# A change to a kernel

A Trainium2 kernel in Tile for eight cores. Each change is traced through the code before it is run; then its result is given, and at the end why.

## The inputs

From the reference program:

~~~python
D_MODEL = 1024
BATCH = 1
SEQ = 4096
DEPTH = 1
CHUNK = 64
EPS = 1e-6
D_MIX = D_MODEL
A_WIDTH = D_MIX // 4
A_HEADS = 4
A_HEAD_DIM = A_WIDTH // A_HEADS
SGU_BLOCK = 128
B_WIDTH = D_MIX // 4
POOL_WINDOWS = (2, 4, 8, 16)
B_GROUPS = len(POOL_WINDOWS)
B_GROUP_DIM = B_WIDTH // B_GROUPS
C_WIDTH = D_MIX - A_WIDTH - B_WIDTH
C_HEADS = 8
C_HEAD_DIM = C_WIDTH // C_HEADS
CONV_WIDTH = 4
LRU_C = 8.0
SPLIT_SIZES = (A_WIDTH, A_WIDTH, A_WIDTH, B_WIDTH, B_WIDTH, C_WIDTH, C_WIDTH)
D_IN = sum(SPLIT_SIZES)
SPLIT_POINTS = tuple(int(v) for v in np.cumsum(SPLIT_SIZES)[:-1])
kernel_name = 'hybrid_sgu_pool_rglru_parallel_heads'
_drawn_inputs = setup_float32
def setup_float32(seed: int = 0) -> dict:
    key = jax.random.key(0)
    ks = jax.random.split(key, 20)
    f32 = jnp.float32
    x = jax.random.normal(ks[0], (BATCH, SEQ, D_MODEL), f32)
    norm_g = 1.0 + 0.1 * jax.random.normal(ks[1], (DEPTH, D_MODEL), f32)
    w_in = jax.random.normal(ks[2], (DEPTH, D_MODEL, D_IN), f32) * D_MODEL ** -0.5
    sgu_norm_g = 1.0 + 0.1 * jax.random.normal(ks[3], (DEPTH, A_WIDTH), f32)
    sgu_w = jax.random.normal(ks[4], (DEPTH, A_HEADS, SGU_BLOCK, SGU_BLOCK), f32) * SGU_BLOCK ** -0.5
    sgu_b = 1.0 + 0.1 * jax.random.normal(ks[5], (DEPTH, A_HEADS, SGU_BLOCK), f32)
    pool_w = jax.random.normal(ks[6], (DEPTH, B_GROUPS, B_GROUP_DIM, B_GROUP_DIM), f32) * B_GROUP_DIM ** -0.5
    pool_b = 0.02 * jax.random.normal(ks[7], (DEPTH, B_WIDTH), f32)
    pool_scale = 1.0 + 0.1 * jax.random.normal(ks[8], (DEPTH, B_WIDTH), f32)
    conv_w = jax.random.normal(ks[9], (DEPTH, CONV_WIDTH, C_WIDTH), f32) * CONV_WIDTH ** -0.5
    conv_b = 0.02 * jax.random.normal(ks[10], (DEPTH, C_WIDTH), f32)
    lru_wa = jax.random.normal(ks[11], (DEPTH, C_HEADS, C_HEAD_DIM, C_HEAD_DIM), f32) * C_HEAD_DIM ** -0.5
    lru_ba = 0.02 * jax.random.normal(ks[12], (DEPTH, C_WIDTH), f32)
    lru_wx = jax.random.normal(ks[13], (DEPTH, C_HEADS, C_HEAD_DIM, C_HEAD_DIM), f32) * C_HEAD_DIM ** -0.5
    lru_bx = 0.02 * jax.random.normal(ks[14], (DEPTH, C_WIDTH), f32)
    u = jax.random.uniform(ks[15], (DEPTH, C_WIDTH), f32, 0.9, 0.999)
    a0 = u ** (1.0 / LRU_C)
    lru_lambda = jnp.log(a0) - jnp.log1p(-a0)
    branch_norm_g = 1.0 + 0.1 * jax.random.normal(ks[16], (DEPTH, D_MIX), f32)
    w_out = jax.random.normal(ks[17], (DEPTH, D_MIX, D_MODEL), f32) * D_MIX ** -0.5
    final_g = 1.0 + 0.1 * jax.random.normal(ks[18], (D_MODEL,), f32)
    return {'x': x, 'norm_g': norm_g, 'w_in': w_in, 'sgu_norm_g': sgu_norm_g, 'sgu_w': sgu_w,
            'sgu_b': sgu_b, 'pool_w': pool_w, 'pool_b': pool_b, 'pool_scale': pool_scale,
            'conv_w': conv_w, 'conv_b': conv_b, 'lru_wa': lru_wa, 'lru_ba': lru_ba,
            'lru_wx': lru_wx, 'lru_bx': lru_bx, 'lru_lambda': lru_lambda,
            'branch_norm_g': branch_norm_g, 'w_out': w_out, 'final_g': final_g}
def setup_float32(seed=0):
    import zlib
    import numpy as np
    out = dict(_drawn_inputs(seed))
    spreads = {}
    factors = {'sgu_norm_g': 12.946, 'sgu_b': 10.163, 'pool_b': 7.492, 'lru_ba': 29.703, 'lru_bx': 26.156}
    for name, (base, spread) in spreads.items():
        noise = np.random.default_rng([zlib.crc32(name.encode()), seed]).standard_normal(out[name].shape)
        drawn = base * np.exp(spread * noise) if base else spread * noise
        out[name] = __import__('jax').numpy.asarray(drawn.astype(out[name].dtype))
    for name, factor in factors.items():
        out[name] = (out[name] * factor).astype(out[name].dtype)
    return out
def setup_inputs():
    return {k: jnp.asarray(v).astype(jnp.bfloat16) for k, v in setup_float32(0).items()}
~~~

## The kernel

This version passes the check below. Lines that stand in the diff are not repeated here, as marked.

~~~python
from contextlib import ExitStack
import ml_dtypes
import numpy as np
import concourse.bass as bass
from concourse import mybir
from concourse.libnrt import ArmIdentity, fabric_of
BF = mybir.dt.bfloat16
F32 = mybir.dt.float32
ET = mybir.EngineType
ALU = mybir.AluOpType
AF = mybir.ActivationFunctionType
ARMS = [ArmIdentity(k, n=128) for k in range(128)]
EPS = 1e-6
N = 512
H = 16
def input_shard_spec():
    return {}
def _mask(src, dst):
    return fabric_of("TRN2").reachable_engines(src.pa.rid, src.pa.pnc // 2, dst.pa.rid, dst.pa.pnc // 2)
def _core(arm, rank):
    want = arm.logical - arm.logical % 8 + rank
    return next(a for a in ARMS if a.logical == want)
def _const_blob():
    c = np.zeros((128, 512), np.float32)
    c[:, 0:128] = np.eye(128)
    for h in range(4):
        c[h, 128 + h * 64:192 + h * 64] = 1
    c[:, 384:512] = 1
    return c.astype(ml_dtypes.bfloat16)
def _rank_table():
    t = np.zeros((8, 128, 52), np.float32)
    wins = (2, 4, 8, 16)
    for r in range(8):
        t[r, :, 0:8] = (np.arange(8) < r)[None, :]
        t[r, :, 8:16] = (np.arange(8) >= r)[None, :]
        for j in range(2):
            for s in range(2):
                w = wins[2 * j + s]
                cnt = np.minimum(np.arange(16) + 1, w) if r == 0 else np.full(16, w)
                t[r, s * 64:(s + 1) * 64, 16 + j * 16:32 + j * 16] = w / cnt
                t[r, s * 64:(s + 1) * 64, 49 + j] = 1.0 / w
        t[r, :, 48] = float(r > 0)
    return t
def kernel(tc, ins, outs):
    nc = tc.nc
    out = outs[0]
    V, S, G, P = nc.vector, nc.scalar, nc.gpsimd, nc.tensor
    x = ins["x"][0]
    blob_d = nc.inline_tensor(_const_blob(), name="blobc")
    tab_d = nc.inline_tensor(_rank_table(), name="rankt")
    with (
        tc.sbuf_pool(name="keep", bufs=1) as kp,
        tc.sbuf_pool(name="mid", bufs=2) as mk,
        tc.psum_pool(name="pc", bufs=4) as pcp,
        tc.psum_pool(name="pf", bufs=3) as pfp,
        tc.psum_pool(name="psm", bufs=1) as psm,
        ExitStack() as es,
    ):
        early = ExitStack()
        ek = early.enter_context(tc.sbuf_pool(name="early", bufs=1))
        Gt = [kp.tile([128, 7, 1024], BF, name=f"G{t}") for t in range(4)]
        ex_in = kp.tile([128, 8], F32, name="ex_in")
        ex = kp.tile([128, 8, 8], F32, name="ex")
        def pc(shape=None, dt=F32):
# ... lines 65 to 77 stand in the diff
            epst = kp.tile([128, 2], F32, name="epst")
            V.memset(epst[:], EPS)
            mhalf = kp.tile([128, 8], F32, name="mhalf")
            V.memset(mhalf[:], -0.5)
# ... lines 82 to 88 stand in the diff
                o0 = 0
                for c0, c1 in cols:
# ... lines 91 to 97 stand in the diff
            def blockdiag(eng, name, n):
                w = kp.tile([128, n, 128], BF, name="bd" + name)
                V.memset(w[:], 0.0)
                src = ins[name][0].rearrange("(e two) i o -> two i e o", two=2)
                eng.dma_start(out=w[0:64, :, 0:64], in_=src[0])
# ... lines 103 to 136 stand in the diff
            pbr = kp.tile([1, 256], BF, name="pbr")
            G.dma_start(out=pbr[:], in_=ins["pool_b"][0:1, :])
# ... lines 139 to 219 stand in the diff
            V.tensor_tensor(sp[:, 3], sp[:, 3], sp[:, 2], ALU.mult)
            V.scalar_tensor_tensor(sp[:, 3], sp[:, 0], 0.0, sp[:, 3], ALU.max, ALU.add)
            nk2 = kp.tile([128, 4], F32, name="nk2")
            pk4 = kp.tile([128, 4], F32, name="pk4")
# ... lines 224 to 374 stand in the diff
                V.tensor_tensor(hp[:], ex[:, :, 4:8], mb, ALU.mult)
# ... lines 376 to 413 stand in the diff
                    rank = arm.logical % 8
                    if rank == 0:
                        tot = sum(bin(_mask(_core(arm, r), arm)).count("1") for r in range(1, 8))
                        nc.sync.dma_start(out=ov[t][:, 0, :], in_=o[:])
                        cc.wait_inc(cc.sems[t], tot, acquire=[Gt[t][:]])
                        nc.sync.dma_start(out=ov[t][:, 1:8, :], in_=Gt[t][:])
                    else:
# ... lines 421 to 434 stand in the diff
~~~

## The check

Each version is built for the chip and then run in the instruction-level simulator with its race detector on. The run must end, and the outputs must be finite and agree with the reference within bounds. A version can fail by a data race, a semaphore race, a deadlock, NaN or inf, wrong values, a read of memory that it has not written, or a refusal by the build. The simulator fills memory that was never written with NaN and refuses most reads of bytes that still belong to an earlier tile. Tile gives a tile its slot at its first write; tiles of one tag take their slots in the order in which the code first writes them, while other ready work may be reordered; a deadlock over slots is found when the kernel is built.

## Change 1, to the kernel above

~~~diff
--- before.py
+++ after.py
@@ -65,13 +65,9 @@
             return pcp.tile(shape or [128, N], dt, name="c")
         def pf(shape=None, dt=F32):
             return pfp.tile(shape or [128, N], dt, name="f")
-        def after(later, earlier):
-            tc.add_manual_dep(later.ins, earlier.ins.name,
-                              mybir.DependencyInfo(mybir.DependencyClass.NoSync, mybir.DependencyReason.DATA),
-                              reason="order")
         with tc.collective(
             replica_groups=[list(range(8))], shared_outs=[ex[:]] + [g[:] for g in Gt], sems=5
-        ) as cc:
+        ) as cc, tc.manual_schedule(engines={ET.PE, ET.Activation, ET.DVE, ET.Pool}):
             pid = nc.sync.partition_id()
             warm = kp.tile([128, N], BF, name="warm")
             V.memset(warm[:], 0.0)
@@ -82,7 +78,8 @@
             xt = [kp.tile([128, 1024], BF, name=f"x{t}") for t in range(4)]
             xh = ek.tile([16, 1024], BF, name="xh")
             blob = kp.tile([128, 512], BF, name="blob")
-            vr = kp.tile([52, 128], BF, name="vr")
+            vra = kp.tile([28, 128], BF, name="vra")
+            vrb = kp.tile([20, 128], BF, name="vrb")
             win_r = ins["w_in"][0].rearrange("(k p) e -> p k e", p=128)
             def wcols(eng, nm, *cols):
                 w = kp.tile([128, 8, sum(c1 - c0 for c0, c1 in cols)], BF, name="w" + nm)
@@ -91,7 +88,7 @@
                     eng.dma_start(out=w[:, :, o0:o0 + c1 - c0], in_=win_r[:, :, c0:c1])
                     o0 += c1 - c0
                 return w
-            def row(eng, name, r0, n):
+            def row(eng, vr, name, r0, n):
                 a = ins[name][0]
                 a = a.rearrange("(r c) -> r c", c=128) if len(a.shape) == 1 else a.rearrange("k (r c) -> (k r) c", c=128)
                 eng.dma_start(out=vr[r0:r0 + n, :], in_=a)
@@ -103,34 +100,34 @@
                 eng.dma_start(out=w[64:128, :, 64:128], in_=src[1])
                 return w
             S.dma_start(out=blob[:], in_=blob_d[:, :])
-            row(S, "norm_g", 0, 8)
-            row(S, "conv_w", 36, 16)
-            row(S, "conv_b", 8, 4)
-            for t in range(4):
+            row(S, vra, "norm_g", 0, 8)
+            row(S, vra, "conv_w", 12, 16)
+            row(S, vra, "conv_b", 8, 4)
+            wcx = [wcols(S, "cx0", (1280, 1536))]
+            S.activation(epst[:, 1:2], epst[:, 0:1], AF.Sqrt)
+            for t in range(2):
                 nc.sync.dma_start(out=xt[t][:], in_=x[bass.ds(pid * 512 + t * 128, 128), :])
-                if t < 2:
-                    w = wcols(S if t == 0 else nc.sync, f"cx{t}", (1280 + 256 * t, 1536 + 256 * t))
-                    wcx = [w] if t == 0 else wcx + [w]
             nc.sync.dma_start(out=xh[:], in_=x[bass.ds(((pid + 7) % 8) * 512 + 496, 16), :])
-            S.activation(epst[:, 1:2], epst[:, 0:1], AF.Sqrt)
-            row(G, "lru_lambda", 20, 4)
-            row(G, "lru_ba", 12, 4)
-            row(G, "lru_bx", 16, 4)
-            row(G, "branch_norm_g", 24, 8)
-            V.memset(vr[32:36, :], 0.0)
             tab = kp.tile([128, 52], F32, name="tab")
             nc.sync.dma_start(out=tab[:], in_=tab_d[bass.ds(pid, 1), :, :].rearrange("o p c -> (o p) c"))
+            for t in range(2, 4):
+                nc.sync.dma_start(out=xt[t][:], in_=x[bass.ds(pid * 512 + t * 128, 128), :])
+            wcx.append(wcols(nc.sync, "cx1", (1536, 1792)))
+            row(G, vrb, "lru_lambda", 0, 4)
+            row(G, vrb, "lru_ba", 4, 4)
+            row(G, vrb, "lru_bx", 8, 4)
+            row(G, vrb, "branch_norm_g", 12, 8)
             ident, ones = blob[:, 0:128], blob[:, 384:512]
             wa = blockdiag(nc.sync, "lru_wa", 4)
             wx = blockdiag(nc.sync, "lru_wx", 4)
             wbx = wcols(nc.sync, "bx", (768, 1024))
             wuv = wcols(nc.sync, "uv", (0, 512))
             wz = wcols(nc.sync, "z", (512, 768), (1024, 1280))
-            wcz = wcols(nc.sync, "cz", (1792, 2304))
             wout = kp.tile([128, 8, 1024], BF, name="wout")
             wo_r = ins["w_out"][0].rearrange("(k p) d -> p k d", p=128)
             nc.sync.dma_start(out=wout[:, 0:4, :], in_=wo_r[:, 0:4, :])
             nc.sync.dma_start(out=wout[:, 4:8, :], in_=wo_r[:, 4:8, :])
+            wcz = wcols(nc.sync, "cz", (1792, 2304))
             wpool = blockdiag(G, "pool_w", 2)
             ps_bc = kp.tile([128, 256], BF, name="ps_bc")
             G.dma_start(out=ps_bc[:], in_=ins["pool_scale"][0:1, :].to_broadcast([128, 256]))
@@ -139,81 +136,106 @@
             ws = kp.tile([128, 4, 128], BF, name="ws")
             G.dma_start(out=ws[:], in_=ins["sgu_w"][0].rearrange("h i j -> i h j"))
             sgb = kp.tile([4, 128], BF, name="sgb")
-            G.dma_start(out=sgb[:], in_=ins["sgu_b"][0])
             sg_bc = kp.tile([128, 256], BF, name="sg_bc")
-            G.dma_start(out=sg_bc[:], in_=ins["sgu_norm_g"][0:1, :].to_broadcast([128, 256]))
             fg_bc = kp.tile([128, 1024], BF, name="fg_bc")
-            G.dma_start(out=fg_bc[:], in_=ins["final_g"].rearrange("(o d) -> o d", o=1).to_broadcast([128, 1024]))
             wps = pc()
-            for _ in range(13):
+            for _ in range(11):
                 P.matmul(wps[:], warm[:, 0:128], warm[:], start=True, stop=True)
-            vps = pf([128, 64], BF)
-            P.transpose(vps[:, 0:52], vr[:], ident[0:52, 0:52])
-            vt = kp.tile([128, 52], F32, name="vt")
-            V.tensor_copy(vt[:], vps[:, 0:52])
-            def rstd_of(ss, n, dim, eps, tag):
-                ms = mk.tile([128, 4], F32, name="ms" + tag)
-                G.tensor_scalar(ms[:, 0:n], ss, 1.0 / dim, eps, ALU.mult, ALU.add)
+            def vec_t(vr, n, nm):
+                ps = pf([128, 32], BF)
+                P.transpose(ps[:, 0:n], vr[:], ident[0:n, 0:n])
+                v_ = kp.tile([128, n], F32, name=nm)
+                V.tensor_copy(v_[:], ps[:, 0:n])
+                return v_
+            va = vec_t(vra, 28, "va")
+            hT = kp.tile([128, 8, H + N], BF, name="hT")
+            def rstd_of(ms, n, tag):
                 rs = mk.tile([128, 4], F32, name="rs" + tag, bufs=4)
-                G.tensor_tensor(rs[:, 0:n], ms[:, 0:n], mhalf[:, 0:n], ALU.pow)
+                G.tensor_tensor(rs[:, 0:n], ms, mhalf[:, 0:n], ALU.pow)
                 return rs
-            hT = kp.tile([128, 8, H + N], BF, name="hT")
-            last_sqrt = []
-            def norm_x(xsrc, np_, halo):
+            def norm_act(xsrc, np_):
                 ss = mk.tile([128, 2], F32, name="ssx", bufs=5)
                 junk = ek.tile([128, 1024], BF, name="junk")
-                S.activation(junk[0:np_, :], xsrc, AF.Square, accum_out=ss[0:np_, 0:1])
-                last_sqrt[:] = [S.activation(ss[0:np_, 1:2], ss[0:np_, 0:1], AF.Sqrt, bias=epst[0:np_, 0:1],
-                                             scale=1.0 / 1024)]
+                S.activation(junk[0:np_, :], xsrc, AF.Square, accum_out=ss[0:np_, 0:1], scale=1.0 / 32)
+                S.activation(ss[0:np_, 1:2], ss[0:np_, 0:1], AF.Sqrt, bias=epst[0:np_, 0:1])
+                return ss
+            def norm_dve(xsrc, np_, ss, halo=False):
                 V.reciprocal(ss[0:np_, 0:1], ss[0:np_, 1:2])
                 if halo:
                     V.tensor_scalar(ss[0:np_, 0:1], ss[0:np_, 0:1], tab[0:np_, 48:49], None, ALU.mult)
                 xn = ek.tile([128, 1024], BF, name="xn", bufs=3)
                 V.tensor_scalar(xn[0:np_, :], xsrc, ss[0:np_, 0:1], None, ALU.mult)
                 return xn
-            def trans_x(xn, np_, c0):
+            def trans_pe(xn, np_):
                 ps = pf([128, 8, 128], BF)
                 for k in range(8):
                     P.transpose(ps[:, k, 0:np_], xn[0:np_, k * 128:(k + 1) * 128], ident[0:np_, 0:np_])
-                nk = 5 if np_ == 128 else 8
+                return ps
+            def trans_ev(ps, np_, c0, nk):
                 V.tensor_tensor(hT[:, 0:nk, c0:c0 + np_], ps[:, 0:nk, 0:np_],
-                                vt[:, 0:nk].unsqueeze(2).to_broadcast([128, nk, np_]), ALU.mult)
+                                va[:, 0:nk].unsqueeze(2).to_broadcast([128, nk, np_]), ALU.mult)
                 for k in range(nk, 8):
-                    S.activation(hT[:, k, c0:c0 + np_], ps[:, k, 0:np_], AF.Copy, scale=vt[:, k:k + 1])
+                    S.activation(hT[:, k, c0:c0 + np_], ps[:, k, 0:np_], AF.Copy, scale=va[:, k:k + 1])
             def proj(w, j, c0, c1, ps):
                 for k in range(8):
                     P.matmul(ps, w[:, k, j * 128:(j + 1) * 128], hT[:, k, c0:c1], start=k == 0, stop=k == 7)
-            xns = [norm_x(xt[0][:], 128, False), norm_x(xt[1][:], 128, False)]
-            cps = [pc() for _ in range(4)]
-            for t in range(4):
-                trans_x(xns[t], 128, H + t * 128)
-                if t < 3:
-                    xns.append(norm_x(xt[t + 2][:], 128, False) if t < 2 else norm_x(xh[:], 16, True))
-                if t == 2:
-                    trans_x(xns[4], 16, 0)
-                for e in range(4):
+            cps = []
+            def cxq(t, *es_):
+                for e in es_:
                     proj(wcx[e // 2], e % 2, H + t * 128, H + (t + 1) * 128, cps[e][:, t * 128:(t + 1) * 128])
+            s0 = norm_act(xt[0][:], 128)
+            n0 = norm_dve(xt[0][:], 128, s0)
+            s1 = norm_act(xt[1][:], 128)
+            p0 = trans_pe(n0, 128)
+            trans_ev(p0, 128, H, 5)
+            n1 = norm_dve(xt[1][:], 128, s1)
+            cps.extend(pc() for _ in range(4))
+            cxq(0, 0)
+            p1 = trans_pe(n1, 128)
+            s2 = norm_act(xt[2][:], 128)
+            trans_ev(p1, 128, H + 128, 6)
+            cxq(0, 1)
+            cxq(1, 0, 1)
+            n2 = norm_dve(xt[2][:], 128, s2)
+            p2 = trans_pe(n2, 128)
+            sh = norm_act(xh[:], 16)
+            cxq(0, 2, 3)
+            trans_ev(p2, 128, H + 256, 7)
+            s3 = norm_act(xt[3][:], 128)
+            nh = norm_dve(xh[:], 16, sh, True)
+            ph = trans_pe(nh, 16)
+            cxq(1, 2, 3)
+            trans_ev(ph, 16, 0, 8)
+            n3 = norm_dve(xt[3][:], 128, s3)
+            p3 = trans_pe(n3, 128)
+            cxq(2, 0, 1)
+            trans_ev(p3, 128, H + 384, 8)
+            cxq(2, 2, 3)
             halo_ps = psm.tile([128, 6, 16], F32, name="small")
-            cx = []
+            cx = [ek.tile([128, H + N], BF, name=f"cx{e}") for e in range(4)]
             for e in range(4):
-                c = ek.tile([128, H + N], BF, name=f"cx{e}")
                 proj(wcx[e // 2], e % 2, 0, H, halo_ps[:, e, :])
-                cx.append(c)
-            for e in range(4):
-                V.tensor_copy(cx[e][:, 0:H], halo_ps[:, e, :])
-                S.activation(cx[e][:, H:], cps[e][:], AF.Copy)
             cd = kp.tile([128, 4, 4, 128], BF, name="cd")
             for e in range(4):
                 G.tensor_tensor(cd[:, e], ident.unsqueeze(1).to_broadcast([128, 4, 128]),
-                                vt[:, 36 + e:52:4].unsqueeze(2).to_broadcast([128, 4, 128]), ALU.mult)
-            lam = vt[:, 20:24]
+                                va[:, 12 + e:28:4].unsqueeze(2).to_broadcast([128, 4, 128]), ALU.mult)
+            G.dma_start(out=sgb[:], in_=ins["sgu_b"][0])
+            G.dma_start(out=sg_bc[:], in_=ins["sgu_norm_g"][0:1, :].to_broadcast([128, 256]))
+            G.dma_start(out=fg_bc[:], in_=ins["final_g"].rearrange("(o d) -> o d", o=1).to_broadcast([128, 1024]))
+            vb = vec_t(vrb, 20, "vb")
+            lam = vb[:, 0:4]
             sp = kp.tile([128, 6, 4], F32, name="sp")
             V.tensor_scalar(sp[:, 0], lam, -1.0, None, ALU.mult)
             V.tensor_tensor(sp[:, 1], lam, sp[:, 0], ALU.min)
-            i1 = S.activation(sp[:, 1], sp[:, 1], AF.Exp)
-            after(i1, last_sqrt[0])
+            S.activation(sp[:, 1], sp[:, 1], AF.Exp)
             V.tensor_scalar(sp[:, 2], sp[:, 1], 1.0, None, ALU.add)
-            ln_i = S.activation(sp[:, 3], sp[:, 2], AF.Ln)
+            S.activation(sp[:, 3], sp[:, 2], AF.Ln)
+            S.activation(epst[:, 1:2], epst[:, 0:1], AF.Exp)
+            for e in range(4):
+                V.tensor_copy(cx[e][:, 0:H], halo_ps[:, e, :])
+            for e in range(4):
+                cxq(3, e)
+                S.activation(cx[e][:, H:], cps[e][:], AF.Copy)
             V.tensor_scalar(sp[:, 2], sp[:, 2], -1.0, 1e-30, ALU.add, ALU.add)
             V.reciprocal(sp[:, 2], sp[:, 2])
             V.scalar_tensor_tensor(sp[:, 3], sp[:, 3], 1e-30, sp[:, 1], ALU.add, ALU.mult)
@@ -224,151 +246,217 @@
             V.tensor_scalar(nk2[:], sp[:, 3], -4.0, None, ALU.mult)
             V.tensor_scalar(pk4[:], sp[:, 3], 2.0, None, ALU.mult)
             hb = kp.tile([128, 8], F32, name="hb")
-            V.tensor_scalar(hb[:], vt[:, 12:20], 0.5, None, ALU.mult)
-            a_t, b_t, th_t = [], [], []
+            V.tensor_scalar(hb[:], vb[:, 4:12], 0.5, None, ALU.mult)
+            convs, a_t, b_t, th_t = [], [], [], []
             sumr = kp.tile([128, 4], F32, name="sumr")
-            gate_acts = []
-            for e in range(4):
+            def conv(e):
                 cvp = pc()
                 for k in range(4):
                     P.matmul(cvp[:], cd[:, e, k, :], cx[e][:, H - 3 + k:H - 3 + k + N], start=k == 0, stop=k == 3)
-                conv = ek.tile([128, N], BF, name=f"conv{e}")
-                V.tensor_scalar(conv[:], cvp[:], vt[:, 8 + e:9 + e], None, ALU.add)
+                c_ = ek.tile([128, N], BF, name=f"conv{e}")
+                V.tensor_scalar(c_[:], cvp[:], va[:, 8 + e:9 + e], None, ALU.add)
+                convs.append(c_)
+            def gates(e):
                 pr, pi = pc(), pc()
-                P.matmul(pr[:], wa[:, e, :], conv[:], start=True, stop=True)
-                P.matmul(pi[:], wx[:, e, :], conv[:], start=True, stop=True)
+                P.matmul(pr[:], wa[:, e, :], convs[e][:], start=True, stop=True)
+                P.matmul(pi[:], wx[:, e, :], convs[e][:], start=True, stop=True)
                 tr = ek.tile([128, N], F32, name="tr", bufs=2)
-                i1 = S.activation(tr[:], pr[:], AF.Tanh, bias=hb[:, e:e + 1], scale=0.5, accum_out=sumr[:, e:e + 1])
-                after(i1, ln_i)
+                S.activation(tr[:], pr[:], AF.Tanh, bias=hb[:, e:e + 1], scale=0.5, accum_out=sumr[:, e:e + 1])
                 b = kp.tile([128, N], BF, name=f"b{e}")
                 S.activation(b[:], pi[:], AF.Tanh, bias=hb[:, 4 + e:5 + e], scale=0.5)
                 a = kp.tile([128, N], F32, name=f"a{e}")
                 S.activation(a[:], tr[:], AF.Exp, bias=nk2[:, e:e + 1], scale=nk2[:, e:e + 1])
                 th = ek.tile([128, N], BF, name=f"th{e}")
-                gate_acts.append(S.activation(th[:], tr[:], AF.Tanh, bias=pk4[:, e:e + 1], scale=pk4[:, e:e + 1]))
-                V.scalar_tensor_tensor(b[:], b[:], 1.0, conv[:], ALU.add, ALU.mult)
-                V.scalar_tensor_tensor(b[:], a[:], 1.0, b[:], ALU.add, ALU.mult)
+                S.activation(th[:], tr[:], AF.Tanh, bias=pk4[:, e:e + 1], scale=pk4[:, e:e + 1])
                 a_t.append(a)
                 b_t.append(b)
                 th_t.append(th)
-            lt = kp.tile([128, 4], F32, name="lt")
-            V.scalar_tensor_tensor(lt[:], sumr[:], float(N), nk2[:], ALU.add, ALU.mult)
-            gate_acts.append(S.activation(ex_in[:, 0:4], lt[:], AF.Exp))
-            sqrts = []
-            for e in range(4):
-                i1 = S.activation(th_t[e][:], th_t[e][:], AF.Sqrt)
-                for g_ in gate_acts:
-                    after(i1, g_)
-                sqrts.append(i1)
-                V.tensor_tensor(b_t[e][:], th_t[e][:], b_t[e][:], ALU.mult)
-                h1 = ek.tile([128, N], F32, name="h1", bufs=2)
-                V.tensor_tensor_scan(h1[:], a_t[e][:], b_t[e][:], 0.0, ALU.mult, ALU.add)
-                V.tensor_copy(ex_in[:, 4 + e:5 + e], h1[:, N - 1:N])
-            with tc.high_priority():
-                inc = cc.remote_dma_broadcast_einops(ex[:], ex_in[:], remote_sem=cc.sems[4], repeat="R p f -> S p R f")
-                cc.wait_inc(cc.sems[4], inc, acquire=[ex[:]])
+            def gstt(e):
+                V.scalar_tensor_tensor(b_t[e][:], b_t[e][:], 1.0, convs[e][:], ALU.add, ALU.mult)
+                V.scalar_tensor_tensor(b_t[e][:], a_t[e][:], 1.0, b_t[e][:], ALU.add, ALU.mult)
+            L = H + N
             bxs = []
-            for j in range(2):
+            def bx(j):
                 c = ek.tile([128, H + N], BF, name=f"bx{j}")
                 ps = pf()
                 proj(wbx, j, H, H + N, ps[:])
-                S.activation(c[:, H:], ps[:], AF.Copy)
                 proj(wbx, j, 0, H, halo_ps[:, 4 + j, :])
+                V.tensor_copy(c[:, H:], ps[:])
                 V.tensor_copy(c[:, 0:H], halo_ps[:, 4 + j, :])
                 bxs.append(c)
-            L = H + N
             def add_shift(dst, src, p0, p1, lo, sh):
                 G.tensor_tensor(dst[p0:p1, lo:L], src[p0:p1, lo:L], src[p0:p1, lo - sh:L - sh], ALU.add)
-            pbt = []
-            for j in range(2):
-                fin, s2 = (ek.tile([128, L], F32, name="pw", bufs=3) for _ in range(2))
+            fins, pbt = [], []
+            def windows(j):
+                fin = ek.tile([128, L], F32, name=f"fin{j}")
+                s2 = ek.tile([128, L], F32, name="s2")
                 if j == 0:
                     add_shift(s2, bxs[0], 64, 128, 1, 1)
                     add_shift(fin, s2, 64, 128, 3, 2)
                     add_shift(fin, bxs[0], 0, 64, 1, 1)
                 else:
-                    s4 = ek.tile([128, L], F32, name="pw", bufs=3)
+                    s4 = ek.tile([128, L], F32, name="s4")
                     add_shift(s2, bxs[1], 0, 128, 1, 1)
                     add_shift(s4, s2, 0, 128, 3, 2)
                     add_shift(fin, s4, 0, 64, 7, 4)
                     add_shift(s2, s4, 64, 128, 7, 4)
                     add_shift(fin, s2, 64, 128, 15, 8)
+                fins.append(fin)
+            def pool_p(j):
+                fin = fins[j]
                 V.tensor_tensor(fin[:, H:H + 16], fin[:, H:H + 16], tab[:, 16 + 16 * j:32 + 16 * j], ALU.mult)
                 p_ = kp.tile([128, N], BF, name=f"pb{j}")
                 V.scalar_tensor_tensor(p_[:], fin[:, H:], tab[:, 49 + j:50 + j], bxs[j][:, H:], ALU.mult, ALU.subtract)
                 pbt.append(p_)
+            st_ab = [dict() for _ in range(4)]
+            def ht(t, k):
+                return hT[:, k, H + t * 128:H + (t + 1) * 128]
+            def uv_mm(t):
+                d = st_ab[t]
+                uv = pf()
+                for k in range(8):
+                    P.matmul(uv[:], ht(t, k), wuv[:, k, :], start=k == 0, stop=k == 7)
+                d["uv"] = uv
+            def uv_ev(t, on_dve):
+                d = st_ab[t]
+                uv = d["uv"]
+                ss = mk.tile([128, 4], F32, name="ssab")
+                junk = mk.tile([128, 256], BF, name="junkv")
+                u = mk.tile([128, 256], BF, name="u")
+                if on_dve:
+                    V.tensor_copy(u[:], uv[:, 0:256])
+                    vc = mk.tile([128, 256], F32, name="vc", bufs=1)
+                    V.tensor_copy(vc[:], uv[:, 256:512])
+                    V.scalar_tensor_tensor(junk[:], vc[:], 1.0 / 256, vc[:], ALU.mult, ALU.mult,
+                                           accum_out=ss[:, 0:1])
+                else:
+                    S.activation(junk[:], uv[:, 256:512], AF.Square, accum_out=ss[:, 0:1], scale=1.0 / 16)
+                    S.activation(u[:], uv[:, 0:256], AF.Copy)
+                G.tensor_scalar(ss[:, 0:1], ss[:, 0:1], EPS, None, ALU.add)
+                d.update(ss=ss, junk=junk, u=u, rv=rstd_of(ss[:, 0:1], 1, "v"))
+            def v_ev(t):
+                d = st_ab[t]
+                v = mk.tile([128, 256], BF, name="v")
+                V.scalar_tensor_tensor(v[:], d["uv"][:, 256:512], d["rv"][:, 0:1], sg_bc[:], ALU.mult, ALU.mult)
+                d["v"] = v
+            def z_mm(t):
+                zz = pf()
+                for k in range(8):
+                    P.matmul(zz[:], ht(t, k), wz[:, k, :], start=k == 0, stop=k == 7)
+                st_ab[t]["zz"] = zz
+            def silu2(dst, src, nm):
+                tz = mk.tile([128, N], BF, name="tz")
+                tv = tz[:] if len(src.shape) == 2 else tz[:].rearrange("p (a b) -> p a b", a=2)
+                S.activation(tv, src, AF.Tanh, scale=0.5)
+                V.scalar_tensor_tensor(dst, tv, 1.0, src, ALU.add, ALU.mult)
+            def z_ev(t):
+                sz = mk.tile([128, N], BF, name="sz")
+                silu2(sz[:], st_ab[t]["zz"][:], "a")
+                st_ab[t]["sz"] = sz
+            def sgu_a(t):
+                d = st_ab[t]
+                yp = pf()
+                d["yp"] = yp
+                P.matmul(yp[:, 0:256], sgb[:], blob[0:4, 128:384], start=True, stop=False)
+                for h in range(4):
+                    P.matmul(yp[:, h * 64:(h + 1) * 64], wsT[:, h, :], d["v"][:, h * 64:(h + 1) * 64],
+                             start=False, stop=h == 3)
+            def sgu_b(t):
+                yp = st_ab[t]["yp"]
+                P.matmul(yp[:, 256:512], ones[0:1, :], pbr[:], start=True, stop=False)
+                for j in range(2):
+                    P.matmul(yp[:, 256 + j * 128:384 + j * 128], pbt[j][:, t * 128:(t + 1) * 128], wpool[:, j, :],
+                             start=False, stop=j == 1)
+            def ya_ev(t):
+                d = st_ab[t]
+                ya = mk.tile([128, 256], BF, name="ya")
+                V.tensor_tensor(ya[:], d["yp"][:, 0:256], d["u"][:], ALU.mult)
+                S.activation(d["junk"][:], ya[:], AF.Square, accum_out=d["ss"][:, 1:2], scale=1.0 / 16)
+                d["ya"] = ya
+            def yb_ev(t):
+                d = st_ab[t]
+                S.activation(d["junk"][:], d["yp"][:, 256:512], AF.Square, accum_out=d["ss"][:, 2:3], scale=1.0 / 16)
+                G.tensor_scalar(d["ss"][:, 1:3], d["ss"][:, 1:3], EPS, None, ALU.add)
+                d["rs"] = rstd_of(d["ss"][:, 1:3], 2, "ab")
+            def yt_ev(t):
+                d = st_ab[t]
+                yt = mk.tile([128, N], BF, name="yt")
+                V.scalar_tensor_tensor(yt[:, 0:256], d["ya"][:], d["rs"][:, 0:1], d["sz"][:, 0:256], ALU.mult, ALU.mult)
+                V.scalar_tensor_tensor(yt[:, 256:512], d["yp"][:, 256:512], d["rs"][:, 1:2], d["sz"][:, 256:512],
+                                       ALU.mult, ALU.mult)
+                tp = pf([128, 4, 128], BF)
+                for k in range(4):
+                    P.transpose(tp[:, k, :], yt[:, k * 128:(k + 1) * 128], ident)
+                yT = mk.tile([128, 4, 128], BF, name="yT")
+                S.activation(yT[:], tp[:], AF.Copy)
+                d["yT"] = yT
+            def ab_out(t):
+                d = st_ab[t]
+                for dh in range(2):
+                    ds = slice(dh * 512, (dh + 1) * 512)
+                    ps = pf()
+                    for k in range(4):
+                        P.matmul(ps[:], d["yT"][:, k, :], wout[:, k, ds], start=k == 0, stop=k == 3)
+                    V.tensor_tensor(xo[t][:, ds], ps[:], xt[t][:, ds], ALU.add)
+            conv(0)
+            conv(1)
+            gates(0)
+            bx(0)
+            gates(1)
+            windows(0)
+            gstt(0)
+            conv(2)
+            bx(1)
+            gates(2)
+            windows(1)
+            gstt(1)
+            conv(3)
             V.memset(ws[0:64, :, 64:128], 0.0)
             wsp = pf([128, 4, 128], BF)
             for h in range(4):
                 P.transpose(wsp[:, h, :], ws[:, h, :], ident)
             wsT = kp.tile([128, 4, 128], BF, name="wsT")
             V.tensor_copy(wsT[:], wsp[:])
+            gates(3)
+            uv_mm(0)
+            gstt(2)
+            pool_p(0)
             V.tensor_tensor(wpool[:].rearrange("p e o -> p (e o)"), wpool[:].rearrange("p e o -> p (e o)"), ps_bc[:], ALU.mult)
             V.tensor_tensor(pbr[:], pbr[:], ps_bc[0:1, :], ALU.mult)
-            for k in range(8):
-                G.tensor_scalar(wout[:, k, :], wout[:, k, :], vt[:, 24 + k:25 + k], 1.0, ALU.mult, ALU.mult)
+            uv_ev(0, True)
+            z_mm(0)
+            gstt(3)
+            for k in range(4, 8):
+                V.tensor_scalar(wout[:, k, :], wout[:, k, :], vb[:, 12 + k:13 + k], 0.5, ALU.mult, ALU.mult)
+            lt = kp.tile([128, 4], F32, name="lt")
+            V.scalar_tensor_tensor(lt[:], sumr[:], float(N), nk2[:], ALU.add, ALU.mult)
+            S.activation(ex_in[:, 0:4], lt[:], AF.Exp)
+            v_ev(0)
+            sgu_a(0)
+            for e in range(4):
+                S.activation(th_t[e][:], th_t[e][:], AF.Sqrt)
+                V.tensor_tensor(b_t[e][:], th_t[e][:], b_t[e][:], ALU.mult)
+                h1 = ek.tile([128, N], F32, name="h1", bufs=2)
+                V.tensor_tensor_scan(h1[:], a_t[e][:], b_t[e][:], 0.0, ALU.mult, ALU.add)
+                V.tensor_copy(ex_in[:, 4 + e:5 + e], h1[:, N - 1:N])
+            inc = cc.remote_dma_broadcast_einops(ex[:], ex_in[:], remote_sem=cc.sems[4], repeat="R p f -> S p R f")
+            for k in range(4):
+                G.tensor_scalar(wout[:, k, :], wout[:, k, :], vb[:, 12 + k:13 + k], 0.5, ALU.mult, ALU.mult)
+            pool_p(1)
             early.close()
             lk = es.enter_context(tc.sbuf_pool(name="late", bufs=2, reuse_waits="tile"))
             xo = [lk.tile([128, 1024], F32, name=f"xo{t}", bufs=1) for t in range(4)]
             szc = lk.tile([128, 4, N], BF, name="szc", bufs=1)
-            def silu(dst, src):
-                i1 = S.activation(dst, src, AF.Silu)
-                for s_ in sqrts:
-                    after(i1, s_)
-            def cz_half(hf):
-                for p_ in range(2):
-                    ps = pf([128, 2, 256])
-                    for j in range(2):
-                        proj(wcz, 2 * p_ + j, H + hf * 256, H + (hf + 1) * 256, ps[:, j, :])
-                    silu(szc[:, 2 * p_:2 * p_ + 2, hf * 256:(hf + 1) * 256], ps[:])
-            def ab_tile(t):
-                ht = lambda k: hT[:, k, H + t * 128:H + (t + 1) * 128]
-                uv, zz = pf(), pf()
-                for k in range(8):
-                    P.matmul(uv[:], ht(k), wuv[:, k, :], start=k == 0, stop=k == 7)
-                ss = mk.tile([128, 4], F32, name="ssab")
-                junk = mk.tile([128, 256], BF, name="junkv", bufs=1)
-                S.activation(junk[:], uv[:, 256:512], AF.Square, accum_out=ss[:, 0:1])
-                rs = rstd_of(ss[:, 0:1], 1, 256, EPS, "v")
-                v = mk.tile([128, 256], BF, name="v")
-                V.scalar_tensor_tensor(v[:], uv[:, 256:512], rs[:, 0:1], sg_bc[:], ALU.mult, ALU.mult)
-                u = mk.tile([128, 256], BF, name="u")
-                S.activation(u[:], uv[:, 0:256], AF.Copy)
-                for k in range(8):
-                    P.matmul(zz[:], ht(k), wz[:, k, :], start=k == 0, stop=k == 7)
-                sz = mk.tile([128, N], BF, name="sz")
-                silu(sz[:], zz[:])
-                yp = pf()
-                P.matmul(yp[:, 256:512], ones[0:1, :], pbr[:], start=True, stop=False)
+            def cz_mm(hf, p_):
+                ps = pf([128, 2, 256])
                 for j in range(2):
-                    P.matmul(yp[:, 256 + j * 128:384 + j * 128], pbt[j][:, t * 128:(t + 1) * 128], wpool[:, j, :],
-                             start=False, stop=j == 1)
-                P.matmul(yp[:, 0:256], sgb[:], blob[0:4, 128:384], start=True, stop=False)
-                for h in range(4):
-                    P.matmul(yp[:, h * 64:(h + 1) * 64], wsT[:, h, :], v[:, h * 64:(h + 1) * 64], start=False, stop=h == 3)
-                S.activation(junk[:], yp[:, 256:512], AF.Square, accum_out=ss[:, 2:3])
-                ya = mk.tile([128, 256], BF, name="ya")
-                V.tensor_tensor(ya[:], yp[:, 0:256], u[:], ALU.mult)
-                S.activation(junk[:], ya[:], AF.Square, accum_out=ss[:, 1:2])
-                rs = rstd_of(ss[:, 1:3], 2, 256, EPS, "ab")
-                yt = mk.tile([128, N], BF, name="yt")
-                V.scalar_tensor_tensor(yt[:, 0:256], ya[:], rs[:, 0:1], sz[:, 0:256], ALU.mult, ALU.mult)
-                V.scalar_tensor_tensor(yt[:, 256:512], yp[:, 256:512], rs[:, 1:2], sz[:, 256:512], ALU.mult, ALU.mult)
-                tp = pf([128, 4, 128], BF)
-                for k in range(4):
-                    P.transpose(tp[:, k, :], yt[:, k * 128:(k + 1) * 128], ident)
-                yT = mk.tile([128, 4, 128], BF, name="yT")
-                S.activation(yT[:], tp[:], AF.Copy)
-                for dh in range(2):
-                    ds = slice(dh * 512, (dh + 1) * 512)
-                    ps = pf()
-                    for k in range(4):
-                        P.matmul(ps[:], yT[:, k, :], wout[:, k, ds], start=k == 0, stop=k == 3)
-                    V.tensor_tensor(xo[t][:, ds], ps[:], xt[t][:, ds], ALU.add)
+                    proj(wcz, 2 * p_ + j, H + hf * 256, H + (hf + 1) * 256, ps[:, j, :])
+                silu2(szc[:, 2 * p_:2 * p_ + 2, hf * 256:(hf + 1) * 256], ps[:], "c")
             ap = kp.tile([128, 8, 4], F32, name="ap")
             hp = kp.tile([128, 8, 4], F32, name="hp")
             carry = kp.tile([128, 4, 8], F32, name="carry")
             def carry_in():
+                cc.wait_inc(cc.sems[4], inc, acquire=[ex[:]])
                 mb = tab[:, 0:8].unsqueeze(2).to_broadcast([128, 8, 4])
                 omb = tab[:, 8:16].unsqueeze(2).to_broadcast([128, 8, 4])
                 V.tensor_tensor(ap[:], ex[:, :, 0:4], mb, ALU.mult)
@@ -376,38 +464,49 @@
                 V.tensor_tensor(ap[:], ap[:], omb, ALU.add)
                 for e in range(4):
                     V.tensor_tensor_scan(carry[:, e, :], ap[:, :, e], hp[:, :, e], 0.0, ALU.mult, ALU.add)
-            hprev = [None]
             ov = out[0].rearrange("(r t p) d -> t p r d", r=8, t=4, p=128)
-            def c_tile(t):
+            st_c = [dict() for _ in range(4)]
+            def c_scan(t):
+                d = st_c[t]
                 sl = slice(t * 128, (t + 1) * 128)
                 hs = lk.tile([128, 4, 128], F32, name="hs")
                 for e in range(4):
-                    init = carry[:, e, 7:8] if t == 0 else hprev[0][:, e, 127:128]
+                    init = carry[:, e, 7:8] if t == 0 else st_c[t - 1]["hs"][:, e, 127:128]
                     V.tensor_tensor_scan(hs[:, e, :], a_t[e][:, sl], b_t[e][:, sl], init, ALU.mult, ALU.add)
-                hprev[0] = hs
+                d["hs"] = hs
                 sq = lk.tile([128, 4, 128], BF, name="sq")
                 S.activation(sq[:], hs[:], AF.Square)
                 yc = lk.tile([128, 4, 128], BF, name="yc")
                 V.tensor_tensor(yc[:], hs[:], szc[:, :, sl], ALU.mult)
+                d.update(sq=sq, yc=yc)
+            def c_mm(t):
+                d = st_c[t]
                 st = psm.tile([128, 6, 16], F32, name="small")
                 for e in range(4):
-                    P.matmul(st[:, 0, 0:1], sq[:, e, :], ones[:, 0:1], start=e == 0, stop=e == 3)
+                    P.matmul(st[:, 0, 0:1], d["sq"][:, e, :], ones[:, 0:1], start=e == 0, stop=e == 3)
                 ms = mk.tile([128, 1], F32, name="msc")
                 V.tensor_scalar(ms[:], st[:, 0, 0:1], 1.0 / 512, 4 * EPS, ALU.mult, ALU.add)
-                rc = mk.tile([128, 1], F32, name="rsc")
-                G.tensor_tensor(rc[:], ms[:], mhalf[:, 0:1], ALU.pow)
+                d["rc"] = rstd_of(ms[:], 1, "c")
+                d["ps"] = []
+                for dh in range(2):
+                    ps = pc()
+                    for e in range(4):
+                        P.matmul(ps[:], d["yc"][:, e, :], wout[:, 4 + e, dh * 512:(dh + 1) * 512], start=e == 0, stop=e == 3)
+                    d["ps"].append(ps)
+            def c_fin(t):
+                d = st_c[t]
                 ss = mk.tile([128, 2], F32, name="sso")
-                junk = lk.tile([128, 512], BF, name="junk")
                 for dh in range(2):
                     ds = slice(dh * 512, (dh + 1) * 512)
-                    ps = pc()
-                    for e in range(4):
-                        P.matmul(ps[:], yc[:, e, :], wout[:, 4 + e, ds], start=e == 0, stop=e == 3)
-                    V.scalar_tensor_tensor(xo[t][:, ds], ps[:], rc[:], xo[t][:, ds], ALU.mult, ALU.add)
-                    S.activation(junk[:], xo[t][:, ds], AF.Square, accum_out=ss[:, dh:dh + 1])
+                    junk = lk.tile([128, 512], BF, name="junk")
+                    V.scalar_tensor_tensor(xo[t][:, ds], d["ps"][dh][:], d["rc"][:, 0:1], xo[t][:, ds], ALU.mult, ALU.add)
+                    S.activation(junk[:], xo[t][:, ds], AF.Square, accum_out=ss[:, dh:dh + 1], scale=1.0 / 32)
+                d["ss"] = ss
+            def c_out(t):
+                ss = st_c[t]["ss"]
                 sv = mk.tile([128, 1], F32, name="svo")
-                V.tensor_tensor(sv[:], ss[:, 0:1], ss[:, 1:2], ALU.add)
-                rs = rstd_of(sv[:], 1, 1024, EPS, "o")
+                G.tensor_scalar(sv[:], ss[:, 0:1], ss[:, 1:2], EPS, ALU.add, ALU.add)
+                rs = rstd_of(sv[:], 1, "o")
                 o = lk.tile([128, 1024], BF, name="o")
                 V.scalar_tensor_tensor(o[:], xo[t][:], rs[:, 0:1], fg_bc[:], ALU.mult, ALU.mult)
                 for arm in tc.SwitchCoreId([ET.Pool, ET.SP], n=128):
@@ -421,14 +520,63 @@
                         dst = _core(arm, 0)
                         cc.remote_dma(Gt[t][:, rank - 1, :], o[:], remote_sem=cc.sems[t], pid=dst.pa.pnc,
                                       routing_id=dst.pa.rid, dma_engine_mask=_mask(arm, dst))
-            cz_half(0)
-            ab_tile(0)
-            ab_tile(1)
+            z_ev(0)
+            cz_mm(0, 0)
+            cz_mm(0, 1)
+            ya_ev(0)
+            sgu_b(0)
+            yb_ev(0)
+            uv_mm(1)
+            uv_ev(1, False)
             carry_in()
-            c_tile(0)
-            c_tile(1)
-            cz_half(1)
-            ab_tile(2)
-            c_tile(2)
-            ab_tile(3)
-            c_tile(3)
+            c_scan(0)
+            yt_ev(0)
+            v_ev(1)
+            c_mm(0)
+            ab_out(0)
+            z_mm(1)
+            c_scan(1)
+            c_fin(0)
+            z_ev(1)
+            sgu_a(1)
+            sgu_b(1)
+            ya_ev(1)
+            yb_ev(1)
+            c_out(0)
+            cz_mm(1, 0)
+            c_mm(1)
+            yt_ev(1)
+            cz_mm(1, 1)
+            ab_out(1)
+            c_scan(2)
+            c_fin(1)
+            uv_mm(2)
+            uv_ev(2, False)
+            z_mm(2)
+            v_ev(2)
+            z_ev(2)
+            c_out(1)
+            uv_mm(3)
+            sgu_a(2)
+            sgu_b(2)
+            ya_ev(2)
+            yb_ev(2)
+            uv_ev(3, False)
+            z_mm(3)
+            yt_ev(2)
+            v_ev(3)
+            z_ev(3)
+            c_mm(2)
+            ab_out(2)
+            sgu_a(3)
+            sgu_b(3)
+            ya_ev(3)
+            yb_ev(3)
+            c_fin(2)
+            c_scan(3)
+            yt_ev(3)
+            c_out(2)
+            c_mm(3)
+            ab_out(3)
+            c_fin(3)
+            c_out(3)
~~~

### Trace

1. The diff in its order.
- Hunk 1 drops `after` and adds `tc.manual_schedule` for PE, Activation, DVE and Pool.
- Hunks 2 to 4: `vr` splits into `vra` [28,128] and `vrb` [20,128]; row offsets and DMA order move.
- Hunk 5: `vec_t`, `norm_act`, `norm_dve`, `trans_pe`, `trans_ev`, `cxq`; tags `c`, `f`, `small`.
- Hunk 6: `conv`, `gates`, `gstt`, `bx`, `windows`, and per-tile stages. New tags are `fin0`, `fin1`, `s2`, `s4`, `tz` and `vc`; `junkv` goes to two slots. Silu becomes tanh, with 0.5 folded into `wout`.
- Hunks 7 and 8: `c_scan`, `c_mm`, `c_fin`, `c_out`, and the interleaved call list. The wait on `cc.sems[4]` moves into `carry_in`.

2. Do the row offsets agree with their readers? `vra` holds norm_g 0:8, conv_b 8:12, conv_w 12:28. The readers are `va[:, 0:nk]`, `va[:, k:k + 1]`, `va[:, 8 + e:9 + e]` and `va[:, 12 + e:28:4]`. With e=3 the last picks 15, 19, 23, 27, row 4k+e as `(k r)` lays it out. `vrb` holds lambda 0:4, ba 4:8, bx 8:12, branch gain 12:20, read as `vb[:, 0:4]`, `vb[:, 4:12]` and `12 + k`. All 28 and 20 rows are loaded, so the removed memset of rows 32:36 leaves no unwritten row.

3. Can tag `c` (4 slots) lock up in program order? `wps` is never read and frees after 11 matmuls. The four `cps` live until `S.activation(cx[e][:, H:], cps[e][:], AF.Copy)`, which precedes `conv(0)`. Each `cvp`, `pr` and `pi` is read within its own helper. `c_mm(t)` takes two and `c_fin(t)` frees them; the order is c_mm(0), c_fin(0), c_mm(1), c_fin(1), c_mm(2), c_fin(2), c_mm(3), c_fin(3). No cycle.

4. Tag `f` has 3 slots. First trips: `p0`, `p1`, `p2`, `ph`, `p3` are each evacuated before the next is written. Tile 0: `uv` goes at `v_ev(0)`, before `sgu_a(0)` writes `yp`; live are `zz` and `yp`. Around `yt_ev(0)`: `yp`0, `uv`1 and `tp`, three. The crowded trip is t=2: `uv`3, `yp`2 and `zz`3 are live when `yt_ev(2)` needs `tp`. Its vector lines read `yp`2 for the last time before the transposes that write `tp`, which need `yt` anyway. Even if `tp` inherited `uv`3's slot, `v_ev(3)` is on DVE and needs only the earlier Square and pow, not `tp`. No cycle.

5. Do PSUM groups destroy each other? In `yp`, `sgu_a` finishes columns 0:256 before `sgu_b` starts 256:512 with `start=True`. The Trainium skill (PSUM page) says that flag clears bits over the whole bank but not data; the first group adds nothing afterwards, so its sums stay. The same holds for `cps[e]`, filled in 128-column groups, and for `halo_ps`, each group running k=0..7 unbroken on PE. The bank tracker orders `ya_ev`'s read against PE writes to that bank.

6. Are the numbers preserved? `scale=1.0 / 32` inside Square gives x²/1024; 1/16 gives v²/256; the DVE form gives (v/256)·v. EPS is added once before `pow`. `silu2` yields (tanh(z/2)+1)·z = 2·silu, and every `wout` row is multiplied by 0.5: k 4..7 on DVE, 0..3 on Pool. `4 * EPS` matches the doubled `hs` as before. `c_out` forms ss0+ss1+EPS with each part over 1024. Values agree.

7. Operands: `silu2` reads one PSUM tensor and one SBUF tensor; `v_ev` one PSUM. The DVE branch of `uv_ev` copies to `vc` first, so its product has no PSUM pair. The Pool compute operations in the diff touch `ss`, `sv`, `fin` and others, all SBUF.

8. Rotating SBUF tiles: `hs`(2) takes `hs`(0)'s slot after scan 1 read its last column; `sq` and `yc` of tile 0 are consumed by `c_mm(0)` before `c_scan(2)`. `z_ev(1)` follows `yt_ev(0)`, likewise for 2 and 3. `s2` of window 1 waits for window 0's Pool reads. All are ordered by Tile.

9. Broadcast: every `ex_in` column is written before it, and `wait_inc` in `carry_in` precedes the first read of `ex`. All cores send before they wait, so no mutual wait. Which engine carries that wait is not printed.

10. Space. Three pools (`keep`, `mid`, `early`) are open together until `early.close()`. Bytes per partition, small tiles padded to 32.
Keep: four `G` 57344; `ex_in`, `ex`, `epst`, `mhalf` 352; `warm` 1024; `xt` 8192; `blob` 1024; `vra`+`vrb` 512; both `wcx` 8192; `wbx` 4096; `wuv`, `wz`, `wcz` 24576; `tab` 224; `wa`+`wx` 2048; `wout` 16384; `wpool`, `ps_bc`, `pbr` 1536; `ws` 1024; `sgb` 256; `sg_bc` 512; `fg_bc` 2048; `va`+`vb` 224; `hT` 8448; `cd` 4096; `sp` 96; `nk2`, `pk4`, `hb`, `sumr` 128; `b` 4096; `a` 8192; `pb` 2048; `wsT` 1024; `lt` 32; `ap`, `hp`, `carry` 384. Sum 158112.

11. Mid: `ssx` 160; four `rs` tags 512; `ssab` 64; `junkv`, `u`, `v`, `ya` 4096; `vc` 1024; `tz`, `sz`, `yt`, `yT` 8192; `msc`, `sso`, `svo` 192. Sum 14240.
Early: `xh` 2048; `junk` 2048; `xn` 6144; `cx` 4224; `conv` 4096; `tr` 4096; `th` 4096; `h1` 4096; `bx` 2112; `fin0`, `fin1`, `s2`, `s4` 4·2112 = 8448. Sum 41408.
Total 158112 + 14240 + 41408 = 213760.

12. Against what limit? The Trainium skill (SBUF page) gives 224 KiB active less 16 KiB descriptor scratch, about 208 KiB, 212992 bytes. The total is 768 over. Without padding it drops by about 700 bytes, to roughly 213056, still over. As a check on the passing version: `pw` 6336 instead of 8448, one `vr`, one `junkv`, no `tz` or `vc`, and slightly different small tags give 207936, which fits with 5056 to spare. The change adds 5824.

13. Could the overlap be smaller? `late` needs 34816, less than `early`, and reuses its space, so it does not matter. `ya`, `yt`, `yT` and the later `mid` tags are first written after `early.close()`; a builder that shared their space with `early` would fit. The printed pools declare `mid` open throughout, so its slots count with `early`.

14. Weighing: schedule, PSUM groups, values and semaphores closed. The remaining fault is the SBUF total, 768 bytes above the documented room, met at build time before anything runs. The margin is thin and the limit is stated as approximate, so a pass stays plausible. The forecast is a refusal for lack of space.

Verdict before the run: the build refuses it (chance of passing: 42 in 100).

### Result

The version was refused by the build.

~~~text
ValueError: Not enough space for pool "early" with 40.4375 kb per partition, max_allocated=0 in MemoryType.SB. There was 39.53125 kb per partition left
Pool allocated at kernel.py:76
~~~

## Trying a fix

Steps 10 to 12 found it. The message belongs to `early`: it needs 40.4375 kb (41408 bytes, step 11's sum) and 39.53125 kb (40480) is left, so 928 bytes are missing. `vc`, new in `mid`, holds 1024, used once while `early` is open. Tag `h1` there can lend its slot.

~~~diff
--- before.py
+++ after.py
@@ -326,5 +326,5 @@
                 if on_dve:
                     V.tensor_copy(u[:], uv[:, 0:256])
-                    vc = mk.tile([128, 256], F32, name="vc", bufs=1)
+                    vc = ek.tile([128, 256], F32, name="h1", bufs=2)
                     V.tensor_copy(vc[:], uv[:, 256:512])
                     V.scalar_tensor_tensor(junk[:], vc[:], 1.0 / 256, vc[:], ALU.mult, ALU.mult,
~~~

`mid` shrinks by 1024 bytes, leaving 40.53125 kb for an `early` of unchanged 40.4375 kb: 96 bytes to spare. Only `uv_ev(0, True)` takes the branch, before `early.close()`. `vc` and all `h1` tiles are written and read on DVE, `vc` first, so the rotation cannot block. `late` needs 34816 bytes and fits. The risk is a fault that the refusal hid in the new fixed order, such as a slot deadlock or wrong values. Chance of passing: 77 in 100.

The patched version passed the check.

The run confirms the diagnosis: with 1024 bytes taken out of `mid`, the pools fit. It passed in the simulator; the patched version was not run on a chip. The patch cures the fault for the check. It gives up only the separate buffer of `vc`, and its reuse is between DVE instructions that already run in order. Two slots for `xn` instead of three, each read by the transposes before its reuse, would save 2048 bytes.

## Why change 1 failed

The rule follows from the build's message and from step 11's sum, which equals its figure: an SBUF pool whose tiles have no `offset=` needs its full size free at once, counted over all its tags and slots, beside every SBUF pool still open. A tile's short use does not shrink its tag's slots.

Before the change the margin protected these lines. The three `pw` slots served the windows of both groups, `junkv` had one slot, and neither `tz` nor `vc` existed; by the printed shapes the pools then stood 5824 bytes lower.

On a chip. The build refuses this version, so no program exists and nothing reaches a chip.

The trace in hindsight. Steps 10 to 12 decided it, by the right cause. The early total of step 11 is exactly the message's figure.

Step 12's "The total is 768 over", repeated in step 14, holds only against its assumed limit and understates the shortage by 160 bytes. The trace's 172352 for keep plus mid leaves 40640 under its assumed 212992, more than the build found. That gap lies in the limit or in something unprinted. Step 12's "5056 to spare" rests on the same limit; by the build's figures the passing version had 4896.

Step 9's "Which engine carries that wait is not printed" assumes an engine; by default `cc.wait_inc` holds none. Step 1 lists the move of that wait into `carry_in` under hunks 7 and 8; it stands in hunk 6.

The result settles step 13's doubt: no sharing between the two pools saved the space. The patched version, differing only in the pool, tag and `bufs` of one tile, bears out the conclusions of steps 2 to 9 in the simulator.

To carry over. When a change splits a shared tag into several or adds buffers to SBUF pools that are open together, add up slots times padded size for every tag in all of them. In a kernel with about 5 KiB to spare, a few working tiles are enough for a refusal.
